# A change to a kernel

A Trainium2 kernel in Tile for eight cores. Each change is traced through the code before it is run; then its result is given, and at the end why.

## The inputs

From the reference program:

~~~python
D_MODEL = 1024
BATCH = 1
SEQ = 1024
DEPTH = 2
GRID_W = 64
CTX_LEN = 256
EPS = 1e-6
Q_BLOCK = 128
ROPE_THETA = 10000.0
F32 = jnp.float32
POOL_WINDOWS = (2, 4, 8, 16)
POOL_GROUP = D_MODEL // 8
POOL_WIDTH = POOL_GROUP * len(POOL_WINDOWS)
DIFF_HEADS = 4
DIFF_HEAD_DIM = 64
DIFF_V_DIM = 2 * DIFF_HEAD_DIM
DIFF_QK_WIDTH = DIFF_HEADS * 2 * DIFF_HEAD_DIM
DIFF_WIDTH = DIFF_HEADS * DIFF_V_DIM
AB_IN_WIDTH = POOL_WIDTH + 2 * DIFF_QK_WIDTH + DIFF_WIDTH
AB_OUT_WIDTH = POOL_WIDTH + DIFF_WIDTH
MLA_HEADS = 16
MLA_NOPE = 64
MLA_ROPE = 32
MLA_QK = MLA_NOPE + MLA_ROPE
MLA_V = 64
MLA_Q_RANK = 384
MLA_KV_RANK = 256
FFN_HIDDEN = -(-(8 * D_MODEL) // (3 * 256)) * 256
N_AB = (DEPTH + 1) // 2
N_MLA = DEPTH // 2
kernel_name = "hybrid_pool_diffattn_mla_prefix_dit"
~~~

The reference program's inputs, by name, type and shape, before any split over the cores:

~~~text
x: bfloat16 [1, 1024, 1024]
c: bfloat16 [1, 1024]
ctx: bfloat16 [1, 256, 1024]
c_ctx: bfloat16 [1024]
mod_w: bfloat16 [2, 1024, 6144]
mod_b: bfloat16 [2, 6144]
norm_mix_g: bfloat16 [2, 1024]
norm_ffn_g: bfloat16 [2, 1024]
ffn_w_gate: bfloat16 [2, 1024, 2816]
ffn_w_up: bfloat16 [2, 1024, 2816]
ffn_w_down: bfloat16 [2, 2816, 1024]
ab_w_in: bfloat16 [1, 1024, 2048]
ab_w_out: bfloat16 [1, 1024, 1024]
pool_w: bfloat16 [1, 4, 128, 128]
pool_scale: bfloat16 [1, 512]
diff_q_norm_g: bfloat16 [1, 64]
diff_k_norm_g: bfloat16 [1, 64]
diff_lam_q1: bfloat16 [1, 64]
diff_lam_k1: bfloat16 [1, 64]
diff_lam_q2: bfloat16 [1, 64]
diff_lam_k2: bfloat16 [1, 64]
diff_subln_g: bfloat16 [1, 128]
mla_w_dq: bfloat16 [1, 1024, 384]
mla_q_lat_g: bfloat16 [1, 384]
mla_w_uq: bfloat16 [1, 384, 1536]
mla_w_dkv: bfloat16 [1, 1024, 288]
mla_kv_lat_g: bfloat16 [1, 256]
mla_w_ukv: bfloat16 [1, 256, 2048]
mla_q_norm_g: bfloat16 [1, 96]
mla_k_norm_g: bfloat16 [1, 96]
mla_w_out: bfloat16 [1, 1024, 1024]
~~~

## The kernel

This version passes the check below. Parts that the changes do not touch are left out, as marked.

~~~python
import numpy as np
import concourse.bass as bass
from concourse import mybir
F32 = mybir.dt.float32
BF = mybir.dt.bfloat16
F16 = mybir.dt.float16
FR = mybir.dt.float32r
AF = mybir.ActivationFunctionType
OP = mybir.AluOpType
AX = mybir.AxisListType
ET = mybir.EngineType
P = 128
EPS = 1e-6
GROUPS = [list(range(8))]
KB = 1024
def input_shard_spec():
    return {}
def _rope_tables(n_freq):
    f = (10000.0 ** (-np.arange(n_freq, dtype=np.float32) / np.float32(n_freq))).astype(np.float32)
    t = np.arange(1024)
    ang = np.concatenate([(t // 64).astype(np.float32)[:, None] * f, (t % 64).astype(np.float32)[:, None] * f], -1)
    n = 2 * n_freq
    out = np.zeros((P, 2, 10, n), np.float32)
    out[:, 0, :2] = 1.0
    out[:, 0, 2:] = np.cos(ang).reshape(8, P, n).transpose(1, 0, 2)
    out[:, 1, 2:] = np.sin(ang).reshape(8, P, n).transpose(1, 0, 2)
    return out
# ... lines 28 to 31 left out
        def full(n):
            m = np.zeros((n, n), np.float32)
            for t in range(n):
                lo, hi = max(t - w // 2, 0), min(t - w // 2 + w, n)
                m[lo:hi, t] = 1.0 / (hi - lo)
                m[t, t] -= 1.0
            return m
# ... lines 39 to 45 left out
_SZ = {F32: 4, FR: 4, BF: 2, F16: 2}
class Arena:
    def __init__(self, pool, lo, hi):
        self.pool, self.lo, self.hi, self.cur = pool, lo, hi, lo
    def t(self, shape, dt, name, bufs=1):
        n = _SZ[dt]
        for s in shape[1:]:
            n *= s
        n = (n + 31) // 32 * 32
        assert self.cur + n * bufs <= self.hi, (name, self.cur, n * bufs, self.hi)
        off = self.cur
        self.cur += n * bufs
        if bufs == 1:
            return self.pool.tile(shape, dt, name=name, tag=name, offset=off, bufs=1)
        return [self.pool.tile(shape, dt, name=f"{name}_{i}", tag=f"{name}_{i}", offset=off + i * n, bufs=1) for i in range(bufs)]
def kernel(tc, ins, outs):
    nc = tc.nc
    V, A, G, T, SY = nc.vector, nc.scalar, nc.gpsimd, nc.tensor, nc.sync
    out = outs[0]
    def bc(ap, axis, n):
        u = ap.unsqueeze(axis)
        s = list(u.shape)
        s[axis] = n
        return u.to_broadcast(s)
    def allgather(pairs):
        with tc.collective(replica_groups=GROUPS, shared_outs=[d for d, _ in pairs], sems=1) as cc:
            (rv,) = cc.sems
            for d, s in pairs:
                cc.remote_dma_broadcast_einops(d, s, remote_sem=rv, repeat="R p f -> S p R f")
            cc.wait_inc(rv, 16 * len(pairs), acquire=[d for d, _ in pairs])
    def alltoall(dst, src):
        with tc.collective(replica_groups=GROUPS, shared_outs=[dst], sems=1) as cc:
            (rv,) = cc.sems
            cc.remote_dma_broadcast_einops(dst, src, remote_sem=rv, rearrange="R p S f -> S p R f")
            cc.wait_inc(rv, 16, acquire=[dst])
    def rsqrt(dst, src, scale, tmp):
        A.activation(tmp, src, AF.Ln, bias=epsc[0:src.shape[0], :], scale=scale)
        A.activation(dst, tmp, AF.Exp, scale=-0.5)
    def dep(a, b, sync=True):
        tc.add_manual_dep(a.ins, b.ins.name, mybir.DependencyInfo(
            mybir.DependencyClass.Sync if sync else mybir.DependencyClass.NoSync, mybir.DependencyReason.DATA), reason="order")
# ... lines 87 to 92 left out
    with ExitStack() as es:
# ... lines 94 to 96 left out
        def bank(i, shape, dt, name):
            return psp.tile(shape, dt, name=name, tag=f"b{i}", bufs=1)
        NRING, NG = 8, 11
        RING0, WD0, LW0, C0, TOP = 0, 64 * KB, 108 * KB, 137 * KB, 196 * KB
        A.preload_act_table_set("natural_log_exp_and_others")
        ident32 = pp.tile([P, P], F32, name="ident32")
        identb = pp.tile([P, P], BF, name="identb")
        ident16 = pp.tile([P, P], F16, name="ident16")
        onesr = pp.tile([P, P], FR, name="onesr")
        epsc = pp.tile([P, 1], F32, name="epsc")
        rowsA = pp.tile([48, P], BF, name="rowsA")
        rowsB = pp.tile([96, P], BF, name="rowsB")
# ... lines 109 to 118 left out
        vecA = pp.tile([P, 48], F32, name="vecA")
        vecB = pp.tile([P, 96], F32, name="vecB")
        mv = pp.tile([P, 8, 4], F16, name="mv")
        modl = [pp.tile([P, 48, 2], F32, name=f"mod{l}") for l in range(2)]
        G1 = [pp.tile([P, 8, 2], F32, name=f"G1_{l}") for l in range(2)]
        G2 = [pp.tile([P, 8, 2], F32, name=f"G2_{l}") for l in range(2)]
        neglam = pp.tile([P, 1], F32, name="neglam")
        sublng = pp.tile([P, 1], F32, name="sublng")
        hT = pp.tile([P, 8, 160], F32, name="hT")
        sh1 = pp.tile([P, 8, 2], F16, name="sh1")
        shF = [pp.tile([P, 8, 2], F16, name=f"shF{l}") for l in range(2)]
        brow = pp.tile([2, 672], F16, name="brow")
        brT = [pp.tile([2, 2, 512], F16, name="brT")]
        cbt = [pp.tile([P, 4, 2], F16, name=f"cbt{i}") for i in range(4)]
        msk = pp.tile([2, 160], F32, name="msk")
        lg = pp.tile([5, P], BF, name="lg")
        def wslice(w, lo, n):
            return w[:, bass.ds(lo, n)].rearrange("(k p) f -> p k f", p=P)
# ... lines 137 to 194 left out
        PQ = l0.t([P, 10, 320], F32, "PQ")
        qkn = l0.t([P, 10, 2, 65], F32, "qkn")
        UD = l0.t([P, 10, 2, 64], F16, "UD")
        VA = l0.t([P, 10, 129], F16, "VA")
        QT = l0.t([P, 1280], FR, "QT")
        KT = l0.t([P, 1280], FR, "KT")
# ... lines 201 to 210 left out
        def gated(d):
            if gate[0] is not None:
                dep(d, gate[0])
            if chain[0] is not None:
                dep(d, chain[0], False)
            if chain_on[0]:
                chain[0] = d
            return d
        def warm(n, bk, nm, after=None):
            pj = bank(bk, [P, 4, 128], F32, "warm" + nm)
            for i in range(n):
                w_ = T.matmul(pj[:], ident16[:], bc(ident16[:], 1, 4), start=True, stop=True)
                if after is not None and i == 0:
                    dep(w_, after)
        def mod_mms(pm, wm, parts):
            for hf in range(2):
                for q in range(8 * parts):
                    k, hl = q // parts, q % parts
                    T.matmul(pm[:, hf * 2:hf * 2 + 2], wm[:, k, hf * 128:(hf + 1) * 128], mv[:, k, hl * 2:hl * 2 + 2],
                             start=(q == 0), stop=(q == 8 * parts - 1))
        def rope_tab(i, hf):
            sl = slice(hf * 32, hf * 32 + 32)
            so = slice(32 - hf * 32, 64 - hf * 32)
            V.tensor_tensor(tC[:, :, i, sl], rope0[:, 0], bc(growf[:, i, sl], 1, 10), OP.mult)
            G.tensor_tensor(tS[:, :, i, sl], rope0[:, 1], bc((ngrow if hf == 0 else growf)[:, i, so], 1, 10), OP.mult)
        pj_ = {}
        def proj_mm(t, bk, ks):
            if t not in pj_:
                pj_[t] = bank(bk, [P, 512], F32, f"pj{t}")
            for k in ks:
                st_ = aCc[:, k, t * 128:(t + 1) * 128] if t < 2 else aL[k // 4][:, t - 2, k % 4, :]
                T.matmul(pj_[t][:, 0:320], st_, wall[:, k, :], start=(k == 0), stop=(k == 7))
        def proj_ev(t, eng=None):
            if eng is V:
                return V.tensor_copy(PQ[:, t], pj_[t][:, 0:320])
            return A.activation(PQ[:, t], pj_[t][:, 0:320], AF.Copy)
        def rope_a(g, n):
            s = slice(2 * g, 2 * g + 2)
            sq, t1, t2 = sq_[n % 2], t1_[n % 2], t2_[n % 2]
            A.activation(sq[:], PQ[:, s, 0:128], AF.Square)
            src_ = PQ[:, s, 0:128].rearrange("p t (b d) -> p t b d", b=2)
            G.tensor_tensor(t2[:, :, :, 0:32], src_[:, :, :, 32:64], tS[:, s, :, 0:32], OP.mult)
            G.tensor_tensor(t2[:, :, :, 32:64], src_[:, :, :, 0:32], tS[:, s, :, 32:64], OP.mult)
            V.tensor_tensor(t1[:], PQ[:, s, 0:128], tC[:, s].rearrange("p t b d -> p t (b d)"), OP.mult)
            return V.reduce_sum(ssq[:, s], sq[:].rearrange("p t (b d) -> p t b d", b=2), axis=AX.X)
        def rope_b(g, n):
            s = slice(2 * g, 2 * g + 2)
            t1, t2 = t1_[n % 2], t2_[n % 2]
            rsqrt(ssq[:, s], ssq[:, s], 1.0 / 64, lnq[:, s])
            V.tensor_tensor(t1[:], t1[:], t2[:].rearrange("p t b d -> p t (b d)"), OP.add)
            V.tensor_tensor(qkn[:, s, :, 0:64], t1[:].rearrange("p t (b d) -> p t b d", b=2), bc(ssq[:, s], 3, 64), OP.mult)
        def uv(g):
            s = slice(2 * g, 2 * g + 2)
            G.tensor_copy(VA[:, s, 0:128], PQ[:, s, 192:320])
            G.tensor_copy(UD[:, s], bc(PQ[:, s, 128:192], 2, 2))
        def tr_pair(g, n):
            pt = bank(6 + n % 2, [P, 2, 2, 128], F32, f"ptq{g}")
            for b in range(2):
                for i in range(2):
                    T.transpose(out=pt[0:65, b, i, :], in_=qkn[:, 2 * g + i, b, :], identity=ident32[:])
            A.activation(KT[0:65, g * 256:(g + 1) * 256], pt[0:65, 1].rearrange("p a b -> p (a b)"), AF.Copy)
            if n % 2:
                V.tensor_copy(QT[0:65, g * 256:(g + 1) * 256], pt[0:65, 0].rearrange("p a b -> p (a b)"))
            else:
                A.activation(QT[0:65, g * 256:(g + 1) * 256], pt[0:65, 0].rearrange("p a b -> p (a b)"), AF.Copy)
# ... lines 276 to 387 left out
        PT_ = wdA.t([P, 10, 256], F16, "PT", bufs=2)
# ... lines 389 to 402 left out
        def load_gu(l, c, part=None):
            if part == 1:
                gated(SY.dma_start(out=wu_t[l, c][:], in_=ins["ffn_w_up"][l, :, c * 256:(c + 1) * 256].rearrange("(k p) f -> p k f", p=P)))
                return
            o = RING0 + (c % NRING) * 8 * KB
            g_ = big.tile([P, 8, 256], BF, name=f"wg{l}_{c}", tag=f"wg{l}_{c}", offset=o, bufs=1)
            u_ = big.tile([P, 8, 256], BF, name=f"wu{l}_{c}", tag=f"wu{l}_{c}", offset=o + 4 * KB, bufs=1)
            gated(SY.dma_start(out=g_[:], in_=ins["ffn_w_gate"][l, :, c * 256:(c + 1) * 256].rearrange("(k p) f -> p k f", p=P)))
            if part is None:
                gated(SY.dma_start(out=u_[:], in_=ins["ffn_w_up"][l, :, c * 256:(c + 1) * 256].rearrange("(k p) f -> p k f", p=P)))
            wg_t[l, c], wu_t[l, c] = g_, u_
# ... lines 414 to 421 left out
        def l1_latent_loads():
            gated(SY.dma_start(out=wdkv[:], in_=ins["mla_w_dkv"][0].rearrange("(k p) f -> p k f", p=P)))
            gated(SY.dma_start(out=wdq[:], in_=ins["mla_w_dq"][0].rearrange("(k p) f -> p k f", p=P)))
            gated(SY.dma_start(out=wukv[:], in_=wslice(ins["mla_w_ukv"][0], pid * 256, 256)))
            gated(SY.dma_start(out=wuq[:], in_=wslice(ins["mla_w_uq"][0], pid * 192, 192)))
            gated(SY.dma_start(out=lg[0:2, :], in_=ins["mla_kv_lat_g"][0].rearrange("(k p) -> k p", p=P)))
            gated(SY.dma_start(out=lg[2:5, :], in_=ins["mla_q_lat_g"][0].rearrange("(k p) -> k p", p=P)))
# ... lines 429 to 444 left out
        def mod_blocks(bs):
            if bs[0] == 0:
                anch["pm"] = bank(5, [P, 5, 4], F32, "pmx")
            pm = anch["pm"]
            for b in bs:
                mod_mms(pm[:, b], wmx[:, b], 1)
            if bs[-1] == 4:
                anch["pool"] = V.tensor_copy(msx[:].rearrange("p (b f) -> p b f", b=5), pm[:])
# ... lines 453 to 479 left out
        def nk(u):
            return 2 if u == 0 else 10
        def max_pieces(n, after=None):
# ... lines 483 to 489 left out
                    def f(qi=qi, t=t, c=c, nch=nch):
                        w = min(512, w_all - c * 512)
                        sn = bank(sncnt[0] % 3, [P, 512], F32, f"sn{sncnt[0]}")
                        sncnt[0] += 1
                        T.matmul(sn[:, 0:w], QT[:, t * 128:(t + 1) * 128], KT[:, c * 512:c * 512 + w], start=True, stop=True)
                        mxt = mx_[(2 * n + qi) % 3]
                        r_ = V.reduce_max(mxt[:, c:c + 1], sn[:, 0:w], axis=AX.X)
                        if after is not None:
                            dep(r_, after)
                        if c == nch - 1:
                            V.reduce_max(mn_[n % 3][:, qi, 64:65], mxt[:, 0:nch], axis=AX.X, negate=True)
                    out_.append(f)
            return out_
        def max_tr(n):
            u = units[n]
            pm = bank(6, [P, 2, 128], F32, f"pmn{n}")
            for qi in range(2):
                T.transpose(out=pm[0:65, qi, :], in_=mn_[n % 3][:, qi, :], identity=ident32[:])
            A.activation(QT[64:65, u * 256:(u + 1) * 256], pm[64:65].rearrange("p a b -> p (a b)"), AF.Copy)
        def st_group(n, g):
            u = units[n]
            st = bank(3 + stcnt[0] % 2, [P, 2, 256], F32, f"st{stcnt[0]}")
            stcnt[0] += 1
            for j in range(2):
                i = 2 * g + j
                T.matmul(st[:, j, :], KT[:, i * 128:(i + 1) * 128], QT[:, u * 256:(u + 1) * 256], start=True, stop=True)
            return A.activation(PT_[n % 2][:, 2 * g:2 * g + 2, :], st[:], AF.Exp)
# ... lines 517 to 522 left out
                    def f(qi=qi, i=i):
                        T.matmul(po[:, qi, 0:129], PT_[n % 2][:, i, qi * 128:(qi + 1) * 128], VA[:, i, :], start=(i == 0), stop=(i == nk(u) - 1))
                    out_.append(f)
            def fin():
                V.reciprocal(rc_[n % 2][:].unsqueeze(2), po[:, :, 128:129])
                V.tensor_tensor(on_[n % 2][:], po[:, :, 0:128], bc(rc_[n % 2][:], 2, 128), OP.mult)
            def tr():
                pt = bank(6, [P, 2, 128], F16, f"pto{n}")
                for qi in range(2):
                    T.transpose(out=pt[:, qi, :], in_=on_[n % 2][:, qi, :], identity=ident16[:])
                if u == 0:
                    A.activation(osend[:, :, 128:160], pt[:].rearrange("p t (s f) -> p (t s) f", s=4), AF.Copy)
                else:
                    A.activation(osend[:, 2 * u - 2:2 * u, 0:128], pt[:], AF.Copy)
            return out_, fin, tr
        pw_ = {}
        def wo_mm(ms, ks):
            for m in ms:
                if m // 3 not in pw_:
                    pw_[m // 3] = bank(m // 3, [P, 3, 160], F32, f"pwo{m // 3}")
            for k in ks:
                for m in ms:
                    w_ = T.matmul(pw_[m // 3][:, m % 3, :], wo[:, k, m * 128:(m + 1) * 128], mix[:, k, :], start=(k == 0 and m % 3 == 0),
                                  stop=(k == 7), skip_group_check=True)
            return w_
# ... lines 548 to 553 left out
            def mm(i):
                if i == 0:
                    t[0] = bank(bks[0], [P, 4, 2], F32, "c" + nm)
                w_, j, wd_ = tl[i]
                for k in range(8):
                    l_ = T.matmul(t[0][0:wd_, i, 0:nv], w_[:, k, j:j + wd_], col[:, k, 0:nv], start=(k == 0), stop=(k == 7))
                if i == n - 1:
                    full = n if wd_ == 128 else n - 1
                    V.tensor_copy(cb_[:, 0:full, 0:nv], t[0][:, 0:full, 0:nv])
                    if full < n:
                        V.tensor_copy(cb_[0:wd_, full, 0:nv], t[0][0:wd_, full, 0:nv])
                return l_
            def row():
                pr = bank(bks[1], [2, 512], F32, nm)
                for i, (_, _, wd_) in enumerate(tl):
                    T.matmul(pr[0:nv, i * 128:i * 128 + wd_], cb_[0:wd_, i, 0:nv], ident16[0:wd_, 0:wd_], start=True, stop=True)
                m = (n - 1) * 128 + tl[-1][2]
                V.tensor_copy(dst[:, off:off + m], pr[0:nv, 0:m])
            return [lambda i=i: mm(i) for i in range(n)] + [row]
        brF = {0: brT[0], 1: brT[0][0:1]}
        def ffn_bias(l, c, bks):
            return row_bias(f"pfb{l}_{c}", bks, 2 if l == 0 else 1, shF[l], (wg_t[l, c], wu_t[l, c]), brF[l][:, c], 0)
        def spread(ops, n):
            for _ in range(min(n, len(ops))):
                ops.pop(0)()
        def ffn_tiles(l, NT, ar):
            t = {}
            t["fT"] = ar.t([P, 8, NT], F16, f"fT{l}")
            t["hid"] = ar.t([P, 22, NT], F16, f"hid{l}")
            return t
        wd_t = {}
        stt = {}
        def load_wd(l, b):
            w_ = big.tile([P, 22, 256], BF, name=f"wd{l}_{b}", tag=f"wd{l}_{b}", offset=WD0 + b * 11 * KB, bufs=1)
            for q in range(2):
                gated(SY.dma_start(out=w_[:, q * 11:(q + 1) * 11], in_=ins["ffn_w_down"][l, q * 1408:(q + 1) * 1408, b * 256:(b + 1) * 256].rearrange("(k p) f -> p k f", p=P)))
            wd_t[l, b] = w_
        def ffn(l, NT, ar, tt, residual, started, after_gu, pre_block, after_block):
# ... lines 592 to 606 left out
            def gu_banks(c):
                bg, bu = (((1, 3), (2, 4), (5, 6)) if l else ((3, 4), (0, 1), (5, 6)))[c % 3]
                pgu[c] = (bank(bg, [P, 2, NT], F32, f"pg{l}_{c}"), bank(bu, [P, 2, NT], F32, f"pu{l}_{c}"))
            ORD = [0, 3, 6, 1, 4, 7, 2, 5]
            def gu_k(c, k, src, fin):
                for w_, p_ in zip((wg_t[l, c], wu_t[l, c]), pgu[c]):
                    for i in range(2):
                        T.matmul(p_[:, i, :], w_[:, k, i * 128:(i + 1) * 128], src[:, k, :], start=(k == ORD[0] and i == 0), stop=(fin and k == ORD[7]),
                                 skip_group_check=True)
            def first(k):
                if k == ORD[0]:
                    gu_banks(0)
                T.matmul(pss[:, 0:NT], onesr[:], hsq[:, k], start=(k == ORD[0]), stop=(k == ORD[7]))
                gu_k(0, k, hGf, False)
            LAG = 3
# ... lines 622 to 702 left out
        def l1_loads():
# ... lines 704 to 713 left out
            wo1 = st1["wo1"] = big.tile([P, 8, 1024], BF, name="wo1", tag="wo1", offset=LW0, bufs=1)
# ... lines 715 to 745 left out
        def l1_lat():
            lgT, wukf, wuqf = st1["lgT"], st1["wukf"], st1["wuqf"]
            plg = bank(7, [P, 512], BF, "plg")
            T.transpose(out=plg[:, 0:5], in_=lg[:, :], identity=identb[0:5, 0:5])
            V.tensor_copy(lgT[:], plg[:, 0:5])
            st1["row"]()
            for i in range(2):
                G.tensor_scalar(st1["wukf"][:, i], wukv[:, i], lgT[:, i:i + 1], None, op0=OP.mult)
            for i in range(3):
                G.tensor_scalar(st1["wuqf"][:, i], wuq[:, i], lgT[:, 2 + i:3 + i], None, op0=OP.mult)
        def l1_down_banks():
            st1["pss"] = bank(0, [P, 512], F32, "pss1")
            st1["pc"] = bank(1, [P, 2, 160], F32, "pc")
            st1["pkr"] = bank(2, [P, 512], F32, "pkr")
            st1["pq"] = bank(3, [P, 3, 128], F32, "pq")
        def l1_scale(ar, m):
            hG, hsq = st1["hG"], st1["hsq1"][m]
            V.tensor_scalar(hG[:, m, 0:128], hT[:, m, 0:128], G1[1][:, m, 0:1], None, op0=OP.mult)
            V.tensor_scalar(hG[:, m, 128:160], hT[:, m, 128:160], G1[1][:, m, 1:2], None, op0=OP.mult)
            A.activation(hsq[:], hT[:, m], AF.Square)
        def l1_down(ar, m):
            hG, hsq = st1["hG"], st1["hsq1"][m]
            if m == 0:
                l1_down_banks()
            T.matmul(st1["pss"][:, 0:160], onesr[:], hsq[:], start=(m == 0), stop=(m == 7))
            for i in range(2):
                T.matmul(st1["pc"][:, i, :], wdkv[:, m, i * 128:(i + 1) * 128], hG[:, m, :], start=(m == 0 and i == 0), stop=False, skip_group_check=True)
            T.matmul(st1["pkr"][0:32, 0:160], wdkv[:, m, 256:288], hG[:, m, :], start=(m == 0), stop=False, skip_group_check=True)
            for i in range(3):
                T.matmul(st1["pq"][:, i, :], wdq[:, m, i * 128:(i + 1) * 128], hG[:, m, 0:128], start=(m == 0 and i == 0), stop=False, skip_group_check=True)
# ... lines 776 to 808 left out
            def res(m):
                wo_mm([m], range(4, 8))
                p_ = pw_[m // 3][:, m % 3, :]
                V.scalar_tensor_tensor(hT[:, m, 0:128], p_[:, 0:128], modl[0][:, 16 + m, 0:1], xTo[:, m, 0:128], op0=OP.mult, op1=OP.add)
                V.scalar_tensor_tensor(hT[:, m, 128:160], p_[:, 128:160], modl[0][:, 16 + m, 1:2], xTo[:, m, 128:160], op0=OP.mult, op1=OP.add)
            ffn(0, 160, ar0, f0t, res, l1_loads, l1_lat, l1_scale, l1_down)
        NU = len(units)
# ... lines 816 to 900 left out
        with tc.manual_schedule(engines={ET.PE}):
# ... lines 902 to 924 left out
            KN = cb.t([P, 10, 2, 97], F16, "KN")
            QN = cb.t([P, 8, 2, 97], F16, "QN")
# ... lines 927 to 957 left out
        def ctile(t, c):
            if t < 2:
                return cctx[:, c].rearrange("p r f -> p (r f)")[:, t * 128:(t + 1) * 128]
            return cv[:, t - 2, c, 0:128]
        def krtile(t):
            if t < 2:
                return krctx[:].rearrange("p r f -> p (r f)")[:, t * 128:(t + 1) * 128]
            return krall[:, t - 2, 0:128]
# ... lines 966 to 972 left out
        def sskp(g):
            return ssk[0][:, 2 * g:2 * g + 2] if g < 3 else ssk[1][:, 2 * g - 6:2 * g - 4]
        def k_rs(i):
            s = slice(0, 6) if i == 0 else slice(6, 10)
            V.tensor_tensor(ssk[i][:], ssk[i][:], bc(ssr[:, s], 2, 2), OP.add)
            rsqrt(ssk[i][:], ssk[i][:], 1.0 / 96, lnk[i][:])
            G.tensor_tensor(KN[:, s, 0, 64:96], kr1[:, s], bc(ssk[i][:, :, 0], 2, 32), OP.mult)
        def k_rope1(i):
            s = slice(0, 6) if i == 0 else slice(6, 10)
            V.tensor_tensor(KN[:, s, 1, 64:96], kr1[:, s], bc(ssk[i][:, :, 1], 2, 32), OP.mult)
# ... lines 983 to 990 left out
        def k_mm(g, n):
            pk = bank(n, [P, 2, 256], F32, f"pk{g}")
            for i in range(2):
                t = 2 * g + i
                for c in range(2):
                    T.matmul(pk[:, i, :], ctile(t, c), wukf[:, c, :], start=(c == 0), stop=(c == 1))
            pkv[g] = pk[:].rearrange("p t (h d) -> p t h d", h=2)
        def k_sq(g, n):
            A.activation(ksq_[n % 3][:], pkv[g][:, :, :, 0:64], AF.Square)
            V.reduce_sum(sskp(g), ksq_[n % 3][:], axis=AX.X)
        def k_va(g):
            A.activation(VA1[:, 2 * g:2 * g + 2, :, 0:64], pkv[g][:, :, :, 64:128], AF.Copy)
        def k_n(g):
            s = slice(2 * g, 2 * g + 2)
            V.tensor_tensor(KN[:, s, :, 0:64], pkv[g][:, :, :, 0:64], bc(sskp(g), 3, 64), OP.mult)
        def k_tr(g, n):
            ptk[g] = bank(6 - n % 2, [P, 4, 128], F16, f"ptk{g}")
            for i in range(2):
                for h in range(2):
                    T.transpose(out=ptk[g][0:97, h * 2 + i, :], in_=KN[:, 2 * g + i, h, :], identity=ident16[:])
        def k_ev(g, eng):
            dst, src = KT1[0:97, :, g * 256:(g + 1) * 256], ptk[g][0:97].rearrange("p (h t) f -> p h (t f)", h=2)
            if eng is V:
                V.tensor_scalar(dst, src, gcol[:, 0:1], None, op0=OP.mult)
            else:
                A.activation(dst, src, AF.Copy, scale=gcol[:, 0:1])
        qv = qall[:].rearrange("p r (i f) -> p r i f", i=3)
        def q_mm(g, bk):
            pq2 = bank(bk, [P, 2, 256], F32, f"pq2{g}")
            for i in range(2):
                for c in range(3):
                    T.matmul(pq2[:, i, 0:192], qv[:, 2 * g + i, c, :], wuqf[:, c, :], start=(c == 0), stop=(c == 2))
            pq4[g] = pq2[:, :, 0:192].rearrange("p t (h d) -> p t h d", h=2)
        def q_sq(g):
            s = slice(2 * g, 2 * g + 2)
            qs2, qb, qt = qs2_[g % 2], qb_[g % 2], qt_[g % 2]
            A.activation(qb[:], pq4[g], AF.Copy)
            qg = A.activation(qs2[:], pq4[g], AF.Square)
            st1.setdefault("qgate", qg)
            G.tensor_tensor(qt[:, 0], qb[:, :, :, 64:96], bc(tCq[:, s], 2, 2), OP.mult)
            G.tensor_tensor(qt[:, 1, :, :, 0:16], qb[:, :, :, 80:96], bc(tSq[:, s, 0:16], 2, 2), OP.mult)
            G.tensor_tensor(qt[:, 1, :, :, 16:32], qb[:, :, :, 64:80], bc(tSq[:, s, 16:32], 2, 2), OP.mult)
            G.tensor_tensor(qt[:, 0], qt[:, 0], qt[:, 1], OP.add)
        def q_red(g):
            s = slice(2 * g, 2 * g + 2)
            r_ = V.reduce_sum(ssQ[:, s], qs2_[g % 2][:], axis=AX.X)
            if lm[1] is not None:
                dep(r_, lm[1], False)
            rsqrt(ssQ[:, s], ssQ[:, s], 1.0 / 96, lnQ[:, s])
        def q_n(g):
            s = slice(2 * g, 2 * g + 2)
            e = V if g < 2 else G
            e.tensor_tensor(QN[:, s, :, 0:64], qb_[g % 2][:, :, :, 0:64], bc(ssQ[:, s], 3, 64), OP.mult)
            e.tensor_tensor(QN[:, s, :, 64:96], qt_[g % 2][:, 0], bc(ssQ[:, s], 3, 32), OP.mult)
        def q_tr(g, bk=6):
            pt = bank(bk, [P, 4, 128], F16, f"ptq1{g}")
            for i in range(2):
                for h in range(2):
                    T.transpose(out=pt[0:97, h * 2 + i, :], in_=QN[:, 2 * g + i, h, :], identity=ident16[:])
            A.activation(QT1[0:97, :, g * 256:(g + 1) * 256], pt[0:97].rearrange("p (h t) f -> p h (t f)", h=2), AF.Copy)
        def q_rest(g):
            q_mm(g, 7)
            q_sq(g)
            q_red(g)
            q_n(g)
        with tc.manual_schedule(engines={ET.PE, ET.Activation, ET.DVE, ET.Pool}):
            warm(6, 4, "k", qo)
            A.activation(krctx[:], krall[:, :, 128:160], AF.Copy)
            V.tensor_copy(cctx[:], cv[:, :, :, 128:160].rearrange("p r i f -> p i r f"))
            pk2 = bank(5, [P, 10, 32], F32, "pk2")
            k_mm(1, 0)
            for t in [2, 3, 4, 5, 6, 7, 8, 9, 0, 1]:
                T.matmul(pk2[:, t, :], krtile(t), ident16[0:32, 0:32], start=True, stop=True)
            k_mm(2, 1)
            k_mm(0, 2)
            k_mm(3, 3)
            k_mm(4, 4)
            q_mm(0, 7)
            warm(6, 6, "l")
            k_sq(1, 0)
            A.activation(krs[:], pk2[:], AF.Square)
            A.activation(krt[:], pk2[:], AF.Copy)
            V.reduce_sum(ssr[:], krs[:], axis=AX.X)
            G.tensor_tensor(kr2[:, :, 0:16], krt[:, :, 16:32], tSk[:, :, 0:16], OP.mult)
            G.tensor_tensor(kr2[:, :, 16:32], krt[:, :, 0:16], tSk[:, :, 16:32], OP.mult)
            k_sq(2, 1)
            V.tensor_tensor(kr1[:], krt[:], tCk[:], OP.mult)
            k_sq(0, 2)
            V.tensor_tensor(kr1[:], kr1[:], kr2[:], OP.add)
            k_rs(0)
            k_n(1)
            k_sq(3, 0)
            k_rope1(0)
            k_sq(4, 1)
            q_sq(0)
            k_n(2)
            k_n(0)
            k_tr(1, 0)
            k_ev(1, A)
            k_tr(2, 1)
            warm(3, 7, "n2")
            k_rs(1)
            k_ev(2, V)
            k_va(1)
            q_red(0)
            warm(2, 7, "n0")
            k_tr(0, 2)
            k_ev(0, A)
            k_n(3)
            k_rope1(1)
            k_n(4)
            warm(1, 7, "n1")
            k_tr(3, 3)
            k_ev(3, A)
            q_n(0)
            k_va(2)
            k_tr(4, 4)
            k_ev(4, V)
            warm(1, 7, "n3")
            q_tr(0, 5)
            k_va(0)
            warm(2, 7, "n4")
            k_va(3)
            k_va(4)
        gate[0] = st1["qgate"]
        for c in range(NRING):
            load_gu(1, c)
        for b in range(4):
            load_wd(1, b)
        at = Arena(big, C0, C0 + 20 * KB)
        osend1 = at.t([P, 8, 128], F16, "osend1")
        orecv1 = at.t([P, 8, 128], F16, "orecv1")
        PT1 = at.t([P, 10, 2, 128], F16, "PT1", bufs=2)
        mx1 = at.t([P, 2, 3], F32, "mx1", bufs=3)
        on1 = at.t([P, 2, 64], F16, "on1", bufs=2)
        rc1 = at.t([P, 2], F32, "rc1", bufs=2)
        cnt = [0, 0]
        def mx_pieces(t):
            out_ = []
            for h in range(2):
                for c in range(2):
                    def f(h=h, c=c):
                        sn = bank(cnt[0] % 3, [P, 512], F32, f"s1n{cnt[0]}")
                        cnt[0] += 1
                        T.matmul(sn[:], QT1[:, h, t * 128:(t + 1) * 128], KT1[:, h, c * 512:(c + 1) * 512], start=True, stop=True)
                        r_ = V.reduce_max(mx1[t % 3][:, h, c:c + 1], sn[:], axis=AX.X)
                        if lm[0] is not None:
                            dep(r_, lm[0], False)
                            lm[0] = None
                    out_.append(f)
            def f2():
                sn = bank(cnt[0] % 3, [P, 2, 256], F32, f"s1n{cnt[0]}")
                cnt[0] += 1
                for h in range(2):
                    T.matmul(sn[:, h, :], QT1[:, h, t * 128:(t + 1) * 128], KT1[:, h, 1024:1280], start=True, stop=True)
                V.reduce_max(mx1[t % 3][:, :, 2:3], sn[:], axis=AX.X)
                lm[0] = lm[1] = V.reduce_max(mn1[t % 3][:, :, 96:97], mx1[t % 3][:], axis=AX.X, negate=True)
            out_.append(f2)
            return out_
        def mx_tr(t):
            pm = bank(6, [P, 2, 128], F16, f"p1mn{t}")
            for h in range(2):
                T.transpose(out=pm[0:97, h, :], in_=mn1[t % 3][:, h, :], identity=ident16[:])
            A.activation(QT1[96:97, :, t * 128:(t + 1) * 128], pm[96:97], AF.Copy)
        def st1_group(t, g):
            st = bank(3 + cnt[1] % 2, [P, 2, 2, 128], F32, f"s1t{cnt[1]}")
            cnt[1] += 1
            for j in range(2):
                for h in range(2):
                    i = 2 * g + j
                    T.matmul(st[:, j, h, :], KT1[:, h, i * 128:(i + 1) * 128], QT1[:, h, t * 128:(t + 1) * 128], start=True, stop=True)
            A.activation(PT1[t % 2][:, 2 * g:2 * g + 2], st[:], AF.Exp)
        def pv1_pieces(t):
            po = bank(5, [P, 2, 256], F32, f"p1o{t}")
            out_ = []
            for h in range(2):
                for i in range(10):
                    def f(h=h, i=i):
                        T.matmul(po[:, h, 0:65], PT1[t % 2][:, i, h, :], VA1[:, i, h, :], start=(i == 0), stop=(i == 9))
                    out_.append(f)
            def fin():
                V.reciprocal(rc1[t % 2][:].unsqueeze(2), po[:, :, 64:65])
                for h in range(2):
                    A.activation(on1[t % 2][:, h], po[:, h, 0:64], AF.Copy, scale=rc1[t % 2][:, h:h + 1])
            def tr():
                pt = bank(7, [P, 128], F16, f"p1to{t}")
                T.transpose(out=pt[:], in_=on1[t % 2][:].rearrange("p h d -> p (h d)"), identity=ident16[:])
                A.activation(osend1[:, t, :], pt[:], AF.Copy)
            return out_, fin, tr
        fo = {}
        def finish_block(ar, m):
            gi, h = m // 2, m % 2
            if h == 0:
                fo[gi] = (bank(7 if gi % 2 else 0, [P, 256], F32, f"pfo{gi}"), ar.t([P, 256], BF, f"fo{gi}"), ar.t([P, 8, 256], BF, f"fr{gi}"))
            po, f_, fr = fo[gi]
            hs = slice(h * 128, h * 128 + 128)
            T.transpose(out=po[:, hs], in_=hT[:, m, 0:128], identity=ident32[:])
            if gi == 3:
                A.activation(f_[:, hs], po[:, hs], AF.Copy)
            elif h == 1:
                A.activation(f_[:], po[:], AF.Copy)
            if m == 1:
                allgather([(fr[:], f_[:])])
                store(0)
            elif m == 7:
                with tc.collective(replica_groups=GROUPS, shared_outs=[fo[i][2][:] for i in (1, 2, 3)], sems=3) as cc:
                    rv = cc.sems
                    def send(i):
                        cc.remote_dma_broadcast_einops(fo[i][2][:], fo[i][1][:], remote_sem=rv[i - 1], repeat="R p f -> S p R f")
                    send(1)
                    send(2)
                    cc.wait_inc(rv[0], 16, acquire=[fo[1][2][:]])
                    send(3)
                    for i in (2, 3):
                        cc.wait_inc(rv[i - 1], 16, acquire=[fo[i][2][:]])
                for i in (1, 2, 3):
                    store(i)
        def store(g):
            return SY.dma_start(out=out[0, :, g * 256:g * 256 + 256].rearrange("(r p) f -> p r f", p=P), in_=fo[g][2][:])
        def after_attn1():
            ar1 = Arena(big, C0 + 4 * KB, TOP)
            f1t = ffn_tiles(1, 128, ar1)
            spread(bops1, 99)
            spread(bops2, 99)
            def res(m):
                p_ = bank((6, 5, 7)[m // 3], [P, 128], F32, f"pw1{m}")
                for k in range(8):
                    T.matmul(p_[:], st1["wo1"][:, k, m * 128:(m + 1) * 128], orecv1[:, k, :], start=(k == 0), stop=(k == 7))
                V.scalar_tensor_tensor(hT[:, m, 0:128], p_[:], modl[1][:, 16 + m, 0:1], hT[:, m, 0:128], op0=OP.mult, op1=OP.add)
            ffn(1, 128, ar1, f1t, res, lambda: None, lambda: None, lambda ar, m: None, finish_block)
        with tc.manual_schedule(engines={ET.PE}):
            for n, f in enumerate(mx_pieces(0)):
                f()
            bops1, bops2, started1 = [], [], []
            mq = [f for t in range(1, 8) for f in mx_pieces(t)]
            q_rest(1)
            for _ in range(2):
                mq.pop(0)()
            warm(3, 4, "f")
            mx_tr(0)
            warm(2, 4, "h")
            prev = ptr = None
            for t in range(8):
                pv, fin, tr = prev if prev else ([], None, None)
                for g in range(5):
                    st1_group(t, g)
                    if (t, g) in ((0, 2), (1, 4), (3, 4)):
                        q_tr(1 + (t + 1) // 2)
                    if (t, g) in ((0, 4), (2, 3)):
                        q_rest(2 + t // 2)
                    if not mq and not started1:
                        started1.append(1)
                        b0_, b1_ = ffn_bias(1, 0, (0, 1)), ffn_bias(1, 1, (2, 0))
                        bops1 += b0_[:-1]
                        bops2 += b1_[0:1] + b0_[-1:] + b1_[1:]
                    spread(bops1, 1)
                    if g == 3 and t + 1 < 8:
                        mx_tr(t + 1)
                    if g == 2 and ptr:
                        ptr()
                    for _ in range(min(5, len(pv))):
                        pv.pop(0)()
                    if fin and not pv:
                        fin()
                        fin = None
                    for _ in range(2 if t == 0 and g > 1 else 1):
                        if mq:
                            mq.pop(0)()
                ptr = tr
                prev = pv1_pieces(t)
            pv, fin, tr = prev
            for f in pv:
                f()
            ptr()
            fin()
            tr()
            alltoall(orecv1[:], osend1[:])
            after_attn1()
~~~

## The check

Each version is built for the chip and then run in the instruction-level simulator with its race detector on. The run must end, and the outputs must be finite and agree with the reference within bounds. A version can fail by a data race, a semaphore race, a deadlock, NaN or inf, wrong values, a read of memory that it has not written, or a refusal by the build. The simulator fills memory that was never written with NaN and refuses most reads of bytes that still belong to an earlier tile. Tile gives a tile its slot at its first write; tiles of one tag take their slots in the order in which the code first writes them, while other ready work may be reordered; a deadlock over slots is found when the kernel is built.

## Change 1, to the kernel above

~~~diff
--- before.py
+++ after.py
@@ -1234,10 +1234,10 @@
                 pv, fin, tr = prev if prev else ([], None, None)
                 for g in range(5):
                     st1_group(t, g)
-                    if (t, g) in ((0, 2), (1, 4), (3, 4)):
+                    if (t, g) in ((0, 2), (1, 4), (3, 0)):
                         q_tr(1 + (t + 1) // 2)
-                    if (t, g) in ((0, 4), (2, 3)):
-                        q_rest(2 + t // 2)
+                    if (t, g) in ((0, 4), (1, 3)):
+                        q_rest(2 + (t + 1) // 2)
                     if not mq and not started1:
                         started1.append(1)
                         b0_, b1_ = ffn_bias(1, 0, (0, 1)), ffn_bias(1, 1, (2, 0))
~~~

### Trace

1. Hunk by hunk, one hunk with two edits.
 - The third `q_tr` place moves from (3,4) to (3,0). It touches bank 6, `QN` and `QT1`.
 - The second `q_rest` place moves from (2,3) to (1,3), with its argument now `2 + (t + 1) // 2`. It touches bank 7, `qb_`, `qt_`, `qs2_`, `ssQ`, `lnQ` and `QN`.
 - No shape, tag, collective or semaphore is edited.

2. Does each group still run exactly once?
 - `q_tr(1 + (t + 1) // 2)`: (0,2) gives 1, (1,4) gives 1+1=2, (3,0) gives 1+2=3.
 - `q_rest(2 + (t + 1) // 2)`: (0,4) gives 2+0=2, (1,3) gives 2+1=3.
 - Groups `q_rest(1)` and 0 are handled before the loop; `q_tr(0, 5)` precedes it too. All of 0..3 are covered once in both helpers.
 - The producer precedes the consumer each time: group 2 at (0,4) then (1,4), group 3 at (1,3) then (3,0).

3. `q_rest(3)` now comes before `q_tr(2)`. Does it overwrite what `q_tr(2)` reads?
 - `q_tr(2)` reads `QN[:, 2 * g + i, h, :]`, rows 4 and 5. `q_n(3)` writes `s = slice(6, 8)`. These are disjoint.
 - Scratch `qs2_[g % 2], qb_[g % 2], qt_[g % 2]` is slot 1 for group 3 and slot 0 for group 2, so a `q_n(2)` still running on GpSimd keeps its inputs.
 - Slot 1 was last used by group 1, whose `q_n(1)` was written before the loop. The write-after-read edge from those reads to `A.activation(qb[:], pq4[g], AF.Copy)` is on a tile Tile tracks. `ssQ` and `lnQ` use slice 6:8 alone.

4. Bank 7: can the moved `q_mm(3, 7)` block or clobber another tile?
 - Before it, `pq22` at (0,4) is read only by the two activations of `q_sq(2)`; `q_n` reads `qb_`, not `pq4`. So its release needs nothing later on TensorE.
 - `ptr` is None in trips 0 and 1. At the end of trip 1 it becomes the `tr` of tile 0, first called at (2,2). Thus the bank 7 order becomes pq22, pq23, p1to0, where before it was pq22, p1to0, pq23.
 - pq23 is released by `q_sq(3)` on ScalarE, which needs `q_mm(3)` and the free slot 1 scratch. Neither waits for p1to0, so there is no circle over the slot.

5. Bank 6: `q_tr(3)` at (3,0) falls between `mx_tr(3)` at (2,3) and `mx_tr(4)` at (3,3). Each tile there is evacuated by one ScalarE activation that depends only on its own transposes and on work written before it. Therefore the manual TensorE order cannot circle through it.

6. Is `QT1` row 96 harmed? `q_tr` writes `QT1[0:97, :, g*256:(g+1)*256]`, while `mx_tr` writes `QT1[96:97, ...]` afterwards.
 - Columns 512:768 come from `q_tr(2)` at (1,4); `mx_tr(4)` is at (3,3), later.
 - Columns 768:1024 come from `q_tr(3)` at (3,0); `mx_tr(6)` is at (5,3), later. The negated maxima survive.

7. Are the max pieces fed in time? `mq` has 35 pieces, five per tile from tile 1. Two are popped beforehand and eight in trip 0 (1+1+2+2+2), so tiles 1 and 2 are done.
 - The first piece of tile 2 is popped at (0,2), after `q_tr(1)` in the same body.
 - Trip 1 pops tile 3 and trip 2 pops tile 4, after (1,4).
 - Trip 4 pops tile 6, after (3,0); trip 5 pops tile 7. Moving `q_tr(3)` earlier only widens the margin.

8. The VectorE edge `dep(r_, lm[1], False)`: at (1,3) the last finished `f2` is tile 2's, popped at (0,4), so `lm[1]` names an instruction already written. Formerly it was tile 3's at (1,4). Slots apart, a backward edge to an earlier instruction cannot make a cycle. `lm[0]` is still consumed by the next `reduce_max`.

9. Engine legality: `q_n(3)` still takes `e = G`, and its operands `qb_`, `qt_`, `ssQ` and `QN` are SBUF arena tiles by their use. The Trainium skill's PSUM page bars GpSimd from PSUM, and only ScalarE reads `pq4`. The declarations of `qb_`, `qt_` and `ssQ` are left out; the edit adds no tile and ends their uses earlier.

10. Weighing: no fault was found. The riskiest new access is `q_mm(3, 7)` taking bank 7 before p1to0. It is closed by `q_sq`, whose two activations free the bank without any later TensorE work. The indices cover every group once and every reader follows its writer. The forecast is a pass.

Verdict before the run: it passes the check (chance of passing: 96 in 100).

### Result

The version passed the check.

## Why change 1 passed

A near version read memory that it had not written, or went out of bounds:

~~~text
concourse.bass_interp.WorkerFailure: Worker process crashed during simulation: 1 (exit code 1), 2 (exit code 1), 3 (exit code 1), 4 (exit code 1), 5 (exit code 1), 6 (exit code 1), 7 (exit code 1), 8 (exit code 1)
Worker 1 raised RuntimeError: Attempt to read data for sbuf tensor QT1_2305 (id: 205) accessed memory that's potentially conflicting with
- KT_204 (line 59, id: 79)
(The other workers' errors are in this exception's `raised`, and on stderr.)
~~~

From that version to this one:

~~~diff
--- before.py
+++ after.py
@@ -1235,5 +1235,5 @@
                 for g in range(5):
                     st1_group(t, g)
-                    if (t, g) in ((0, 2), (1, 4), (2, 4)):
+                    if (t, g) in ((0, 2), (1, 4), (3, 0)):
                         q_tr(1 + (t + 1) // 2)
                     if (t, g) in ((0, 4), (1, 3)):
~~~

The place that could break most easily is the group index, because `q_tr(1 + (t + 1) // 2)` derives it from the trip where the call stands. At (3,0) it gives 1 + 4 // 2 = 3. With (0,2) and (1,4) giving 1 and 2, and `q_tr(0, 5)` before the loop, `q_tr` writes all 1024 columns of `QT1` once. `q_rest(3)` at (1,3) has filled `QN` rows 6 and 7 by then.

The near version differs only in having (2,4) in that place: 1 + 3 // 2 = 2. Group 2 is transposed twice and group 3 never, so columns 768:1024 are left without data. Their first reader is likely the matmul of `mx_pieces(6)`, popped in trip 4, on `QT1[:, h, t * 128:(t + 1) * 128]`. `mx_tr(6)` at (5,3) would fill only row 96.

The message names `QT1_2305` and, as the earlier holder, `KT_204`; it does not name the reading instruction. The rule comes from the check and the message: most reads of bytes that still belong to an earlier tile are refused. Moving the call to (3,0) makes the writer come one trip before tile 6's pieces.

On a chip. No chip run of this version is shown, and a pass in the simulator leaves that open.

The trace in hindsight. The deciding step is 2, which evaluates both index formulas at every trip; step 7 adds that tile 6 is popped in trip 4, after (3,0). The recount agrees: 35 pieces, two popped beforehand and eight in trip 0. Step 10 ranks bank 7 as the riskiest access, while the near version broke at the index, which step 2 had closed. Steps 3 and 9 rest on left-out declarations of the scratch tiles, and step 9 says so. The pass settles in the simulator the doubts on bank 7, bank 6 and the `lm[1]` edge.

To carry over. When a call is moved to another trip and its argument is computed from the loop variable, evaluate the argument at every listed trip, and check that each column range is written once before the first piece that reads it.
